# A change to a kernel

A Trainium2 kernel in raw Bass. Each change is traced through the code before it is run; then its result is given, and at the end why.

## The inputs

From the reference program:

~~~python
D_MODEL = 1024
BATCH = 1
SEQ = 1024
DEPTH = 1
RET_HEADS = 4
RET_DK = 64
RET_DV = 128
RET_QK = RET_HEADS * RET_DK
RET_V = RET_HEADS * RET_DV
CHUNK = 128
FOX_HEADS = 8
FOX_DH = 64
FOX_W = FOX_HEADS * FOX_DH
Q_BLOCK = 128
D_FF = -(-8 * D_MODEL // (3 * 256)) * 256
ROPE_BASE = 10000.0
EPS = 1e-6
IN_SIZES = (RET_QK, RET_QK, RET_V, RET_V, FOX_W, FOX_W, FOX_W, FOX_HEADS, D_MODEL, D_MODEL)
IN_COLS = sum(IN_SIZES)
ROPE_THETA = 10000.0
RMS_EPS = 1e-6
NEG_INF = -1e30
MLA_HEADS = 8
MLA_Q_RANK = 256
MLA_KV_RANK = 128
MLA_NOPE_DIM = 64
MLA_ROPE_DIM = 32
MLA_V_DIM = 64
MLA_QK_DIM = MLA_NOPE_DIM + MLA_ROPE_DIM
MLA_WIDTH = MLA_HEADS * MLA_V_DIM
DIL_CONFIGS = ((128, 1), (512, 4), (2048, 16))
DIL_GROUPS = len(DIL_CONFIGS)
DIL_HEADS_PER_GROUP = 8
DIL_HEAD_DIM = 64
DIL_HEADS = DIL_GROUPS * DIL_HEADS_PER_GROUP
DIL_QKV_WIDTH = DIL_HEADS * DIL_HEAD_DIM
DIL_WIDTH = DIL_HEADS_PER_GROUP * DIL_HEAD_DIM
IN_WIDTH = sum(IN_SPLITS)
def setup_inputs(seed=0):
    out = dict(first_inputs(seed))
    for name, value in second_inputs(seed + 1).items():
        if name != "x":
            out[name + "_2"] = value
    return out
def setup_inputs(seed=0):
    import zlib
    import numpy as np
    out = dict(_drawn_inputs(seed))
    spreads = {}
    factors = {'g_mix': 3.223,
     'g_ret_norm': 8.0,
     'g_fox_q': 8.0,
     'g_fox_k': 8.0,
     'g_ffn': 4.223,
     'attn_norm_g_2': 8.0,
     'b_gate_2': 22.437,
     'mla_q_norm_g_2': 8.0,
     'mla_kv_norm_g_2': 8.0,
     'final_norm_g_2': 2.669}
    for name, (base, spread) in spreads.items():
        noise = np.random.default_rng([zlib.crc32(name.encode()), seed]).standard_normal(out[name].shape)
        drawn = base * np.exp(spread * noise) if base else spread * noise
        out[name] = __import__('jax').numpy.asarray(drawn.astype(out[name].dtype))
    for name, factor in factors.items():
        out[name] = (out[name] * factor).astype(out[name].dtype)
    return out
~~~

## The kernel

This version passes the check below. Parts that the changes do not touch are left out, as marked.

~~~python
from contextlib import ExitStack
import numpy as np
import concourse.bass as bass
from concourse import mybir
F32 = mybir.dt.float32
F32R = mybir.dt.float32r
I32 = mybir.dt.int32
ACT = mybir.ActivationFunctionType
ALU = mybir.AluOpType
AX = mybir.AxisListType.X
P = 128
S = 1024
D = 1024
NT = S // P
KT = D // P
HALF = 512
D_FF = 2816
FT = D_FF // P
EPS = 1e-6
NEG = -1e30
RH = 4
MLA_SCALE = 96 ** -0.5
# ... lines 23 to 33 left out
def constants():
    c = np.zeros((P, N_CONST), np.float32)
    def put(name, a):
        at, n = CONST[name]
# ... lines 38 to 51 left out
    scale = np.empty((P, 2 * RH))
# ... lines 53 to 67 left out
def weight_units(w):
    units = []
    def unit(*blocks):
        a = np.concatenate(blocks, 1)
        units.append(np.pad(a, ((0, 0), (0, HALF - a.shape[1]))))
    def rows(a, k, c, n):
        return a[P * k:P * k + P, c:c + n]
    w1, w2 = w["w_in"][0], w["w_in_2"][0]
# ... lines 76 to 97 left out
    for c in range(FT):
        blocks = [rows(w[n][0], k, P * c, P) for n in ("w_gate", "w_up") for k in range(KT)]
        for b in range(0, 16, 4):
            unit(*blocks[b:b + 4])
    plain(w["w_down"][0], FT)
# ... lines 103 to 113 stand in the diff
    for h in range(8):
        blocks = [np.concatenate([rows(w2, k, C2[n] + 512 * g + 64 * h, 64) for n in ("q", "k")], 1)
                  for g in range(3) for k in range(KT)]
        blocks += [rows(w2, k, (C2["z_mla"] if h < 4 else C2["z_dil"]) + P * (h % 4), P) for k in range(KT)]
# ... lines 118 to 124 left out
class Line:
    def __init__(self, sem, steps, loops=False):
        self.sem, self.steps, self.per, self.loops, self.n = sem, steps, len(steps), loops, 0
        self.pos = {s: k + 1 for k, s in enumerate(steps)}
        assert len(self.pos) == self.per, "a step's name is not unique"
    def start(self, eng):
        if self.loops:
            eng.sem_inc(self.sem, self.per)
    def at(self, step, i=0):
        return i * self.per + (self.pos[step] + self.per if self.loops else self.pos[step])
    def did(self, ins, step):
        assert self.steps[self.n % self.per] == step, (step, self.steps[self.n % self.per])
        self.n += 1
        ins.then_inc(self.sem, 1)
    def wait(self, eng, step, i=0):
        eng.wait_ge(self.sem, self.at(step, i))
    def wait_before(self, eng, step, i=0):
        eng.wait_ge(self.sem, self.at(step, i) - self.per)
def flat(*parts):
    out = []
    for x in parts:
        out += [x] if isinstance(x, str) else list(x)
    return out
def build_two_blocks(nc, x, g_mix, b_forget, g_ret, g_fq, g_fk, g_ffn, pos, g_attn, b_gate,
                     g_mq, g_mkv, g_final, consts, stream, out, stop=None, dbg=None):
    root = ExitStack()
    with root:
        def sb(name, shape, dt=F32, scope=root):
            return scope.enter_context(nc.sbuf_tensor(name, shape, dt))
        def sem(name):
            return root.enter_context(nc.semaphore(name))
        def scratch(name, shape):
            return nc.dram_tensor(name, shape, F32, kind="Internal").ap()
# ... lines 158 to 163 left out
        ps = root.enter_context(nc.psum_tensor("ps", [P, 8, HALF], F32))
        raw = sb("raw", [P, 2, HALF])
        wh = sb("wh", [P, 2, HALF], F32R)
        wl = sb("wl", [P, 2, HALF], F32R)
# ... lines 168 to 171 left out
        identr = sb("identr", [P, P], F32R)
# ... lines 173 to 177 left out
        w_hi, w_split, begun = sem("w_hi"), sem("w_split"), sem("units_begun")
# ... lines 179 to 186 left out
        def use_unit(pe, u):
            pe.wait_ge(w_split, u + 3)
        def gemm_tokens(pe, units, n, u0, bank_free, line, steps, xh=hth, xl=htl, ready=None):
            last = units[-1][-1]
            for j, blocks in enumerate(units):
                use_unit(pe, u0 + j)
                for k, c in blocks:
# ... lines 194 to 196 left out
                    for t in range(NT):
                        if first:
                            bank_free(t)
                        for q, (a, b) in enumerate(((xh, wh), (xh, wl), (xl, wh))):
                            ins = nc.tensor.matmul(ps[:, t, 0:n], a[:, k, P * t:P * t + P], b[:, j % 2, c:c + n],
                                                   start=first and q == 0, stop=final and q == 2)
                            if (k, c) == blocks[0] and t == 0 and q == 0:
                                ins.then_inc(begun, 1)
                        if final:
                            line.did(ins, steps[t])
        def gemm_features(pe, blocks, u0, bank_free, line):
            for n, (ah, al, k, bank, first, step) in enumerate(blocks):
# ... lines 209 to 213 left out
                for half in range(2):
                    for q, (w, a) in enumerate(((wh, ah), (wl, ah), (wh, al))):
# ... lines 216 to 218 left out
                        if n % 4 == 0 and half == 0 and q == 0:
                            ins.then_inc(begun, 1)
                if step:
                    line.did(ins, step)
        def feature_step(pe, u, k, bank, line, step, halves=(0, 1)):
# ... lines 224 to 234 left out
        def feature_block(pe, u, bank, line, step, after=None):
# ... lines 236 to 239 left out
        class NormStage:
            def __init__(self, name, scope, gain, final=False, X=None, source=None):
# ... lines 242 to 252 left out
                lo = [[f"lo{t}.{h}" for h in range(2)] if not final else [] for t in range(NT)]
# ... lines 254 to 265 left out
            def act(self, act, tile_ready):
# ... lines 267 to 273 left out
                self.a.did(nc.scalar.activation(self.r[:, 0, :], self.ss[:, 0, :], ACT.Sqrt,
                                                scale=1.0 / D, bias=EPS), "sqrt")
# ... lines 276 to 325 left out
        class Retention:
            def __init__(self, scope):
# ... lines 328 to 367 left out
            def act(self, act):
# ... lines 369 to 399 left out
                a.did(nc.scalar.activation(self.stat[:, 1, :], self.stat[:, 0, :], ACT.Sqrt,
                                           scale=1.0 / 128, bias=EPS), "sqrt")
# ... lines 402 to 416 left out
            def dve(self, dve):
# ... lines 418 to 421 left out
                x1, x2 = z[:, :, :, 0, :], z[:, :, :, 1, :]
                T = [self.T[:, k, :].rearrange("p (t h n) -> p t h n", t=NT, h=8) for k in range(4)]
# ... lines 424 to 440 left out
                for c in range(NT):
# ... lines 442 to 445 left out
                    v.wait(dve, f"mask{c}")
                    v.did(nc.vector.tensor_tensor(self.sl[:], self.sf[:], self.sh[:], ALU.subtract), f"sl{c}")
                    if c < NT - 1:
# ... lines 449 to 456 left out
                        v.wait(dve, f"add{c}")
# ... lines 458 to 480 left out
            def pe(self, pe, u0):
# ... lines 482 to 484 left out
                gemm_tokens(pe, k8, HALF, u0 + 8, lambda t: a.wait(pe, f"z{t}"), p, [f"gv{t}" for t in range(NT)])
# ... lines 486 to 490 left out
                st = dict(h=self.sth, l=self.stl)
# ... lines 492 to 498 left out
                for c in range(NT):
# ... lines 500 to 505 left out
                    if c < NT - 1:
                        operands(c + 1)
                        if c:
                            v.wait(pe, f"add{c - 1}")
# ... lines 510 to 535 left out
        class KeyTile:
            def __init__(self, kt, at, mask=None):
                self.kt, self.at, self.mask = kt, at, mask
        class Unit:
# ... lines 540 to 546 stand in the diff
                N = self.N = self.HEADS * len(units)
                self.units = [units[n % 2] for n in range(N)]
                self.tiles = [(n, j) for n, u in enumerate(self.units) for j in range(len(u.tiles))]
                G = self.n_tiles = len(self.tiles)
                self.first = [self.tiles.index((n, 0)) for n in range(N)]
                self.last = [self.first[n] + len(u.tiles) - 1 for n, u in enumerate(self.units)]
                self.slots = range(start, G + 4)
# ... lines 554 to 563 stand in the diff
                        line += names
                    self.max_uses += self.max_guests(s)
                    for n, t in self.maxima_at(s):
                        steps_p.append(f"mx{n}.{t}")
# ... lines 568 to 580 left out
                self.a, self.v, self.p = (Line(sem(f"{name}_{e}"), x) for e, x in (("act", steps_a), ("dve", steps_v), ("pe", steps_p)))
                self.stored = sem(name + "_stored")
            def at(self, d, s):
                return [h for h in range(self.HEADS) if self.per * h + d == s]
# ... lines 585 to 593 left out
                return [n for n in range(self.N) if s == self.last[n]]
            def alloc(self, scope):
                n = self.name
                self.Vh = sb(n + "_vh", [P, NT, self.HEADS, 65], F32R, scope)
# ... lines 598 to 610 stand in the diff
                    self.max_first(pe)
                else:
                    line, _, step = self.max_uses[k - 1]
                    (self.a if line == "a" else self.v).wait(pe, step)
            def saved(self, eng):
                eng.wait_ge(self.stored, 64)
            def act(self, act):
# ... lines 618 to 630 stand in the diff
                        u = self.units[n]
                        p.wait(act, f"r{n}")
                        a.did(nc.scalar.activation(self.row(n // 2, slice(u.q0, u.q0 + HALF)), ps[0:1, self.MAX, :], ACT.Copy), f"row{n}")
                    for n in self.ended(s - 1):
                        p.wait(act, f"pv{self.last[n]}")
# ... lines 636 to 640 left out
                            v.wait(act, f"on{n}")
                            act.dma_start(heads_dram[self.branch][n // 4], self.OT[:]).then_inc(self.stored, 16)
            def dve(self, dve):
# ... lines 644 to 654 stand in the diff
                        p.wait(dve, "mx%d.%d" % due[-1])
                    for n, t in due:
                        keys, _ = self.units[n].maxima[t]
# ... lines 658 to 663 left out
                    for n in self.ended(s - 3):
# ... lines 665 to 668 left out
                        v.did(nc.vector.tensor_tensor(self.OT[64 * hh:64 * hh + 64, u.q0:u.q0 + HALF], self.OS[0:64, n % 2, :],
                                                      ps[0:64, self.OUT + n % 2, :], ALU.mult), f"on{n}")
            def pe(self, pe, u0):
# ... lines 672 to 683 stand in the diff
                        pairs = self.score_pairs(n // 2, slice(P * kt.kt, P * kt.kt + P), slice(u.q0 + kt.at, u.q0 + HALF))
# ... lines 685 to 691 stand in the diff
                        u, kt, h = self.units[n], self.units[n].tiles[j], n // 2
                        if j == 0:
                            if n >= 2:
                                v.wait(pe, f"on{n - 2}")
                            else:
# ... lines 697 to 703 stand in the diff
                        p.did(nc.tensor.matmul(ps[0:65, o, kt.at:HALF], self.Vh[:, kt.kt, h, :], lo, start=False, stop=final), f"pv{s}")
                    self.pe_prep(pe, s, u0)
                    for m, (n, t) in enumerate(self.maxima_at(s)):
                        u = self.units[n]
                        keys, mask = u.maxima[t]
# ... lines 709 to 735 left out
        class Fox(Streamed):
            MX_AT, ROW_AT, NEWTON = ((-7, -6, -5, -4), (-1, -1, -1, 0)), (-2, 4), 3
            V_BANKS = (0, 1, 6, 7)
            STEPS = (2, 0, 1, 2, 2, 2, 2, 1, 1, 1, 2)
            def __init__(self, scope):
                ts = range(NT)
                self.causal_t = sb("fox_causal_t", [P, P], F32R, scope)
                units = [self.unit(qb) for qb in (1, 0)]
                self.V_ORDER = (2, 3, 0, 1, 4, 5, 6, 7)
                def prep(s):
# ... lines 746 to 770 left out
                self.loaded, self.causal_set, self.fixed = sem("fox_loaded"), sem("fox_causal_set"), sem("fox_fixed")
            def unit(self, qb):
                tiles = [KeyTile(k, max(0, P * (k - 4 * qb)), self.causal_t[:] if k >= 4 * qb else None) for k in range(4 * qb + 4)]
                return Unit(0, HALF * qb, HALF, tiles, [(P * (4 * qb + t + 1), causal_r[:]) for t in range(4)])
# ... lines 775 to 781 left out
            def projected(self):
                return ps[:, self.PROJ:self.PROJ + 2, :].rearrange("p a b -> p (a b)")
            def v_pair(self, T, b):
                return T[:, 2 * b:2 * b + 2, 4:8, 0:64]
            def v_bank(self, b):
                return ps[:, self.V_BANKS[b], :].rearrange("p (t h d) -> p t h d", t=2, h=4)
# ... lines 788 to 795 left out
            def act_first(self, act):
                a, v, p = self.a, self.v, self.p
                act.dma_start(self.bf[:], b_forget[0].partition_broadcast(P)).then_inc(self.loaded, 16)
                for half, g in ((0, g_fq), (1, g_fk)):
                    act.dma_start(self.gcol[64 * half:64 * half + 64, :], g.rearrange("a p -> p a"), allow_slow_non_contiguous=True).then_inc(self.loaded, 16)
# ... lines 801 to 804 left out
                act.wait_ge(self.fixed, 8)
# ... lines 806 to 814 left out
            def act_prep(self, act, s):
                a, v, p = self.a, self.v, self.p
                copy = lambda out, x: nc.scalar.activation(out, x, ACT.Copy)
# ... lines 818 to 937 left out
            def project(self, pe, s, u0):
                a, v, p = self.a, self.v, self.p
                for h in range(self.HEADS):
                    o = s - (-9 if h == 1 else self.per * h - 24)
                    steps = (2,) * 8 if h == 1 else self.STEPS
                    if 0 <= o < len(steps):
                        for n in range(sum(steps[:o]), sum(steps[:o + 1])):
                            if n == 0:
                                if h:
                                    a.wait(pe, f"x.{h - 1}")
                                else:
                                    v.wait(pe, "vl3")
                            feature_step(pe, u0 + (12 + 2 * h if h else 8), n // 2, self.PROJ, p, f"g.{h}", (n % 2,))
# ... lines 951 to 1001 left out
            def __init__(self, name, scope, branches, bias):
                self.bias = bias
                self.br = branches
                self.OTh = sb(name + "_oth", [P, 8, S], F32R, scope)
                self.OTl = sb(name + "_otl", [P, 8, S], F32R, scope)
                self.M = sb(name + "_m", [P, KT, S], F32, scope)
                self.sg = sb(name + "_sg", [P, S], F32, scope)
                self.mm = sb(name + "_mm", [P, S], F32, scope)
                self.bg = sb(name + "_bg", [P, 16], F32, scope)
                self.a = Line(sem(name + "_act"), ["g0", "g1"], loops=True)
                self.v = Line(sem(name + "_dve"), ["m0", "m1", "sum"], loops=True)
                self.p = Line(sem(name + "_pe"), ["a0", "a1", "y0", "y1"], loops=True)
                self.ch, self.cl = sem(name + "_mh"), sem(name + "_ml")
                self.loaded = sem(name + "_loaded")
# ... lines 1016 to 1067 left out
            def __init__(self, scope, merge):
                self.m = merge
                self.R = sb("heads_raw", [P, 8, S], F32, scope)
                self.inn = [sem(f"heads_in{k}") for k in range(8)]
                self.hi, self.lo = sem("heads_hi"), sem("heads_lo")
# ... lines 1073 to 1086 left out
            def __init__(self, scope, merge):
                self.m = merge
                self.R = sb("gate_r", [P, 4, S], F32, scope)
                self.Z = sb("gate_z", [P, 4, S], F32, scope)
                self.inn = [sem(f"gate_in{q}") for q in range(4)]
                self.gated, self.hi, self.lo = sem("gate_gated"), sem("gate_hi"), sem("gate_lo")
# ... lines 1093 to 1114 left out
        class OutProjection:
            def __init__(self, name, norm, merge, source):
                self.norm, self.merge, self.source = norm, merge, source
                self.loaded, self.stored = sem(name + "_loaded"), sem(name + "_stored")
                self.v = Line(sem(name + "_dve"), [f"x{c}.{t}" for c in range(2) for t in range(NT)])
                self.p = Line(sem(name + "_pe"), [f"g{c}.{t}" for c in range(2) for t in range(NT)])
# ... lines 1121 to 1138 left out
        class FeedForward:
            def __init__(self, scope, norm):
                self.norm = norm
                self.FF = sb("ff", [P, FT, S], F32, scope)
                with ExitStack() as over:
                    self.g = sb("ff_gate", [P, 2, HALF * 2], F32, over)
                self.a = Line(sem("up_act"), ["s0", "s1"], loops=True)
                self.v = Line(sem("up_dve"), ["m0", "m1"], loops=True)
                self.p = Line(sem("up_pe"), ["g0", "u0", "g1", "u1"], loops=True)
# ... lines 1148 to 1173 left out
        class Down:
            def __init__(self, scope, ff, x_dram):
                self.ff, self.x_dram = ff, x_dram
                self.fh, self.fl = hth, htl
                self.X = sb("down_x", [P, NT, D], F32, scope)
                self.hi, self.lo, self.kdone = sem("down_hi"), sem("down_lo"), sem("down_kdone")
                self.full, self.added = sem("down_full"), sem("down_added")
                self.loaded, self.stored = sem("down_loaded"), sem("down_stored")
# ... lines 1182 to 1209 left out
            def pe(self, pe, u0):
                def step(i, s, c, first=False, final=False):
# ... lines 1212 to 1239 left out
        def rope(dve, line, i, prefix, x1, x2, cos, sin, t1, t2, loops=True):
# ... lines 1241 to 1251 left out
        class Latent:
            def __init__(self, scope, scope_ct):
# ... lines 1254 to 1265 left out
                self.a = Line(sem("lat_act"), flat("cos", "sin", [f"z{t}" for t in ts], "sq", "sqrt0", "sqrt1", ["th" + x for x in tr]))
                self.v = Line(sem("lat_dve"), flat(
                    "pf", "ang", "r0", "r1", "r2", "r3", "r4", "r5", "r6", "c0", "c1", "c2", "c3",
                    "s0", "s1", "rec", "n0", "n1", "g", "kcopy", rope_steps("k"), ["tl" + x for x in tr]))
                self.p = Line(sem("lat_pe"), flat([f"g{t}" for t in ts], ["tq" + x for x in tr]))
            def act(self, act):
                a, v, p = self.a, self.v, self.p
                act.dma_start(self.pi[:], pos.rearrange("a (t p) -> p (a t)", p=P), allow_slow_non_contiguous=True).then_inc(self.loaded, 16)
                act.dma_start(self.G[:, 0:256], g_mq[0].partition_broadcast(P)).then_inc(self.loaded, 16)
                act.dma_start(self.G[:, 256:384], g_mkv[0].partition_broadcast(P)).then_inc(self.loaded, 16)
# ... lines 1276 to 1290 left out
            def dve(self, dve):
                a, v, p = self.a, self.v, self.p
                ts, tt = nc.vector.tensor_scalar, nc.vector.tensor_tensor
                W = self.w
                dve.wait_ge(self.loaded, 48)
                def chain(ins, step):
                    v.did(ins, step)
                    v.wait(dve, step)
# ... lines 1299 to 1336 left out
            def pe(self, pe, u0):
# ... lines 1338 to 1340 left out
                v.wait(pe, "g")
                for w in range(3):
                    for h in range(2):
                        for t in range(4):
# ... lines 1345 to 1366 stand in the diff
            def score_pairs(self, h, keys, cols):
                b = h % 2
                return ((self.Kh[0:97, b, keys], self.Qh[0:97, b, cols]), (self.Kl[0:96, b, keys], self.Qh[0:96, b, cols]),
# ... lines 1370 to 1379 stand in the diff
                return ps[:, self.v_bank(j, b), :].rearrange("p (t h d) -> p t h d", t=2, h=4)
# ... lines 1381 to 1413 stand in the diff
                    ts(st1[:, :, 64 + 16 * q:80 + 16 * q], rope2[:, 0, :, 32:48], 1.0, None, ALU.mult).then_inc(self.staged, 1)
                for q, f in enumerate((-1.0, 1.0)):
# ... lines 1416 to 1509 stand in the diff
        class Dilated:
            HEADS, SLOTS, RING, LEAD = 8, 10, (2, 3, 0), 2
            PAIRS0 = ((0, 7), (1, 2), (3, 4), (5, 6))
            def __init__(self, scope):
# ... lines 1514 to 1549 left out
                self.a = Line(sem("dil_act"), flat(
# ... lines 1551 to 1554 left out
                self.v = Line(sem("dil_dve"), flat(
# ... lines 1556 to 1558 left out
                self.p = Line(sem("dil_pe"), flat(
# ... lines 1560 to 1565 left out
                self.masks_in, self.masks, self.fixed = sem("dil_masks_in"), sem("dil_masks"), sem("dil_fixed")
# ... lines 1567 to 1594 left out
            def pieces(self, g, tile, at):
                if g == 0:
                    q0, q1 = max(P * tile - 64, 0), min(P * tile + 192, S)
# ... lines 1598 to 1632 left out
            def projected(self, g):
                return ps[:, self.bank(g):self.bank(g) + 2, :].rearrange("p a b -> p (a b)")
# ... lines 1635 to 1755 left out
            def dve(self, dve):
# ... lines 1757 to 1780 left out
                def second(s, g):
# ... lines 1782 to 1784 left out
                    X = self.rotated(s, g)
# ... lines 1786 to 1789 left out
                def low(s, g):
                    a.wait(dve, f"qh{s}.{g}")
                    v.wait(dve, f"add{s}.{g}")
                    R = self.rotated(s, g)
                    v.did(tt(self.G[64:128, g, :], R[0:64, :], self.G[0:64, g, :], ALU.subtract), f"ql{s}.{g}")
                    a.wait(dve, f"kh{s}.{g}")
                    v.did(tt(self.F[0:64, g, :], R[64:128, :], self.F[64:128, g, :], ALU.subtract), f"kl{s}.{g}")
# ... lines 1797 to 1857 left out
            def pe(self, pe, u0):
# ... lines 1859 to 1863 left out
                for b in range(4):
                    T = (self.OS if b < 2 else self.OT)[:].rearrange("p (t n) -> p t n", t=NT)
# ... lines 1866 to 2030 left out
        at = 0
# ... lines 2032 to 2167 left out
def kernel(**inputs):
# ... lines 2169 to 2177 left out
    for name, a in given.items():
        arrays[f"in_{name}_dram"] = a
        args.append(nc.dram_tensor(f"in_{name}_dram", a.shape, _mybir.dt.from_np(a.dtype), kind="ExternalInput").ap())
# ... lines 2181 to 2184 left out
~~~

## The check

Each version is built for the chip and then run in the instruction-level simulator with its race detector on. The run must end, and the outputs must be finite and agree with the reference within bounds. A version can fail by a data race, a semaphore race, a deadlock, NaN or inf, wrong values, a read of memory that it has not written, or a refusal by the build. The simulator fills memory that was never written with NaN and refuses most reads of bytes that still belong to an earlier tile.

## Change 1, to the kernel above

~~~diff
--- before.py
+++ after.py
@@ -103,11 +103,11 @@
     for k in range(KT):
         unit(rows(w2, k, C2["lat"], LAT))
     uq, ukv = w["w_uq_2"][0], w["w_ukv_2"][0]
-    for j in range(2):
-        unit(*[rows(ukv, 0, 128 * h + 64, 64) for h in range(4 * j, 4 * j + 4)])
     for h in range(8):
         c = 96 * h
         unit(*[np.concatenate([rows(uq, k, c, 96), rows(uq, k, c + 80, 16), rows(uq, k, c + 64, 16)], 1) for k in range(2)], rows(ukv, 0, 128 * h, 64))
+        for j in range(2 if h == 0 else 0):
+            unit(*[rows(ukv, 0, 128 * i + 64, 64) for i in range(4 * j, 4 * j + 4)])
     for pair in range(4):
         for k in range(KT):
             unit(*[rows(w2, k, C2["v"] + 512 * g + P * pair, P) for g in range(3)])
@@ -540,7 +540,7 @@
             def __init__(self, hh, q0, width, tiles, maxima):
                 self.hh, self.q0, self.width, self.tiles, self.maxima = hh, q0, width, tiles, maxima
         class Streamed:
-            HEADS, PROJ, MAX, OUT = 8, 2, 4, 6
+            HEADS, PROJ, MAX, OUT, LEAD, RING = 8, 2, 4, 6, 1, 2
             def __init__(self, name, branch, units, start, scale, first, prep):
                 self.name, self.branch, self.of_head, self.scale = name, branch, units, scale
                 self.per = sum(len(u.tiles) for u in units)
@@ -554,10 +554,11 @@
                 steps_a, steps_v, steps_p = (list(x) for x in first)
                 self.max_uses = []
                 for s in self.slots:
-                    if 0 <= s + 1 < G:
-                        steps_p.append(f"st{s + 1}")
-                        steps_a += [f"hi{s + 1}", f"p{s + 1}"]
-                        steps_v.append(f"lo{s + 1}")
+                    g = s + self.LEAD
+                    if 0 <= g < G:
+                        steps_p.append(f"st{g}")
+                        steps_a += [f"hi{g}", f"p{g}"]
+                        steps_v.append(f"lo{g}")
                     if 0 <= s < G:
                         steps_p.append(f"pv{s}")
                     for line, names in zip((steps_a, steps_v, steps_p), prep(s)):
@@ -598,13 +599,13 @@
                 self.Vl = sb(n + "_vl", [P, NT, self.HEADS, 64], F32R, scope)
                 self.nm = sb(n + "_nm", [P, self.N, 4], F32R, scope)
                 self.rinv = sb(n + "_rinv", [P, 2, 4], F32, scope)
-                self.PTh = sb(n + "_pth", [P, 2, HALF], F32R, scope)
-                self.PTl = sb(n + "_ptl", [P, 2, HALF], F32R, scope)
+                self.PTh = sb(n + "_pth", [P, self.RING, HALF], F32R, scope)
+                self.PTl = sb(n + "_ptl", [P, self.RING, HALF], F32R, scope)
                 self.OS = sb(n + "_os", [P, 2, HALF], F32, scope)
                 self.OT = sb(n + "_ot", [P, S], F32, scope)
             def scores(self, g):
                 n, j = self.tiles[g]
-                return ps[:, g % 2, self.units[n].tiles[j].at:HALF]
+                return ps[:, g % self.RING, self.units[n].tiles[j].at:HALF]
             def max_free(self, pe, what):
                 k = [use[1] for use in self.max_uses].index(what)
                 if not k:
@@ -618,13 +619,13 @@
                 a, v, p, G = self.a, self.v, self.p, self.n_tiles
                 self.act_first(act)
                 for s in self.slots:
-                    g = s + 1
+                    g = s + self.LEAD
                     if 0 <= g < G:
                         at = self.units[self.tiles[g][0]].tiles[self.tiles[g][1]].at
                         p.wait(act, f"st{g}")
-                        if g >= 2:
-                            p.wait(act, f"pv{g - 2}")
-                        a.did(nc.scalar.activation(self.PTh[:, g % 2, at:HALF], self.scores(g), ACT.Exp, scale=self.scale), f"hi{g}")
+                        if g >= self.RING:
+                            p.wait(act, f"pv{g - self.RING}")
+                        a.did(nc.scalar.activation(self.PTh[:, g % self.RING, at:HALF], self.scores(g), ACT.Exp, scale=self.scale), f"hi{g}")
                         a.did(nc.scalar.activation(self.scores(g), self.scores(g), ACT.Exp, scale=self.scale), f"p{g}")
                     self.act_prep(act, s)
                     for n in self.rows_at(s):
@@ -644,11 +645,11 @@
                 a, v, p, G = self.a, self.v, self.p, self.n_tiles
                 self.dve_first(dve)
                 for s in self.slots:
-                    g = s + 1
+                    g = s + self.LEAD
                     if 0 <= g < G:
                         at = self.units[self.tiles[g][0]].tiles[self.tiles[g][1]].at
                         a.wait(dve, f"p{g}")
-                        v.did(nc.vector.tensor_tensor(self.PTl[:, g % 2, at:HALF], self.scores(g), self.PTh[:, g % 2, at:HALF], ALU.subtract), f"lo{g}")
+                        v.did(nc.vector.tensor_tensor(self.PTl[:, g % self.RING, at:HALF], self.scores(g), self.PTh[:, g % self.RING, at:HALF], ALU.subtract), f"lo{g}")
                     self.dve_prep(dve, s)
                     due = self.maxima_at(s)
                     if due:
@@ -672,12 +673,12 @@
                 a, v, p, G = self.a, self.v, self.p, self.n_tiles
                 self.pe_first(pe, u0)
                 for s in self.slots:
-                    g = s + 1
+                    g = s + self.LEAD
                     if 0 <= g < G:
                         n, j = self.tiles[g]
                         u, kt = self.units[n], self.units[n].tiles[j]
-                        if g >= 2:
-                            v.wait(pe, f"lo{g - 2}")
+                        if g >= self.RING:
+                            v.wait(pe, f"lo{g - self.RING}")
                         if j == 0:
                             a.wait(pe, f"row{n}")
                             self.scores_first(pe, n)
@@ -685,7 +686,7 @@
                         for q, (m, r) in enumerate(pairs):
                             ins = nc.tensor.matmul(self.scores(g), m, r, start=q == 0, stop=q == len(pairs) - 1)
                         if kt.mask is not None:
-                            ins = nc.tensor.matmul(ps[:, g % 2, kt.at:kt.at + P], identr[:], kt.mask, start=False, stop=True, skip_group_check=True)
+                            ins = nc.tensor.matmul(ps[:, g % self.RING, kt.at:kt.at + P], identr[:], kt.mask, start=False, stop=True, skip_group_check=True)
                         p.did(ins, f"st{g}")
                     if 0 <= s < G:
                         n, j = self.tiles[s]
@@ -697,7 +698,7 @@
                                 self.out_first(pe, n)
                         v.wait(pe, f"lo{s}")
                         final = j == len(u.tiles) - 1
-                        hi, lo = self.PTh[:, s % 2, kt.at:HALF], self.PTl[:, s % 2, kt.at:HALF]
+                        hi, lo = self.PTh[:, s % self.RING, kt.at:HALF], self.PTl[:, s % self.RING, kt.at:HALF]
                         o = self.OUT + n % 2
                         nc.tensor.matmul(ps[0:65, o, kt.at:HALF], self.Vh[:, kt.kt, h, :], hi, start=j == 0, stop=False)
                         nc.tensor.matmul(ps[0:64, o, kt.at:HALF], self.Vl[:, kt.kt, h, :], hi, start=False, stop=False)
@@ -1345,22 +1346,23 @@
                             ins = nc.tensor.transpose(ps[:, 2 * w + h, P * t:P * t + P], self.J[:, 4 * h + t, P * w:P * w + P], ident[:])
                         p.did(ins, f"tq{w}.{h}")
         class Latents(Streamed):
-            MX_AT, ROW_AT = ((-7, -6, -5, -4), (0, 1, 2, 3)), (-2, 5)
+            LEAD, RING, PROJ = 2, 3, 3
+            MX_AT, ROW_AT = ((-7, -6, -5, -4), (1, 2, 3, 4)), (-3, 5)
             def __init__(self, scope, lat):
                 self.lat = lat
                 units = [Unit(0, HALF * qb, HALF, [KeyTile(k, 0) for k in range(NT)], [(S, None)] * 4) for qb in range(2)]
                 def prep(s):
-                    at = lambda step, d: [f"{step}.{h}" for h in self.at(d, s)]
-                    return (flat(at("qn", -12), at("qp", -10), at("kh", -8)),
-                            flat(at("t1", -12), at("t2", -12), at("x", -11), at("ql0", -11), at("ql1", -10), at("kl", -8)),
-                            flat(at("q", -13), at("k", -9)))
-                w = [f"{j}.{b}" for j in range(2) for b in range(4)]
-                super().__init__("mla", 2, units, -16, MLA_SCALE,
-                                 (flat(["w" + x for x in w], "tb", "kp0", "kp1"), flat(["wl" + x for x in w], "kq0", "kq1"), ["v0", "v1", "tt", "tk"]), prep)
+                    at = lambda d, *steps: [f"{step}.{h}" for h in self.at(d, s) for step in steps]
+                    four = lambda slot, step: [f"{step}.{b}" for b in range(4)] if s == slot else []
+                    return (flat(four(-18, "w0"), at(-17, "qn0", "qp0"), at(-11, "qn1"), at(-9, "qp1", "kh0"), at(-8, "kh1"), four(-6, "w1")),
+                            flat(at(-19, "ta0", "tb0"), four(-18, "wl0"), at(-18, "x0"), at(-17, "ql0"), at(-16, "qm0"),
+                                 at(-11, "ta1", "tb1"), at(-10, "x1", "ql1"), at(-9, "qm1", "kl0"), at(-8, "kl1"), four(-6, "wl1")),
+                            flat(at(-20, "q0"), ["tt", "tk"] if s == -20 else [], ["v0"] if s == -19 else [], at(-16, "q1"), at(-9, "k0"), at(-8, "k1"), ["v1"] if s == -7 else []))
+                super().__init__("mla", 2, units, -20, MLA_SCALE, (["tb", "kp0", "kp1"], ["kq0", "kq1"], []), prep)
                 self.alloc(scope)
                 f = lambda name: sb("mla_" + name, [P, 2, S], F32R, scope)
                 self.Qh, self.Ql, self.Kh, self.Kl = f("qh"), f("ql"), f("kh"), f("kl")
-                self.TB, self.T = sb("mla_tb", [P, S], F32, scope), sb("mla_t", [P, S], F32, scope)
+                self.TB, self.T = sb("mla_tb", [P, S], F32, scope), sb("mla_t", [P, HALF], F32, scope)
                 self.fixed, self.staged = sem("mla_fixed"), sem("mla_staged")
             def row(self, h, cols):
                 return self.Qh[96:97, h % 2, cols]
@@ -1370,10 +1372,8 @@
                         (self.Kh[0:96, b, keys], self.Ql[0:96, b, cols]))
             def max_pair(self, h, q, k):
                 return self.Qh[0:96, h % 2, q], self.Kh[0:96, h % 2, k]
-            def projected(self, a, b):
-                return ps[a:b, self.PROJ:self.PROJ + 2, :].rearrange("p a b -> p (a b)")
             def v_bank(self, j, b):
-                return (4, 5, 6, 7)[b] if j == 0 else (2, 3, 0, 1)[b]
+                return (0, 1, 2, 6 + j)[b]
             def v_pair(self, T, j, b):
                 return T[:, 2 * b:2 * b + 2, 4 * j:4 * j + 4, 0:64]
             def v_made(self, j, b):
@@ -1381,33 +1381,44 @@
             def act_first(self, act):
                 a, v, p = self.a, self.v, self.p
                 act.wait_ge(self.fixed, 2)
-                for j in range(2):
-                    p.wait(act, f"v{j}")
-                    for b in range(4):
-                        a.did(nc.scalar.activation(self.v_pair(self.Vh, j, b), self.v_made(j, b), ACT.Copy), f"w{j}.{b}")
                 p.wait(act, "tk")
                 a.did(nc.scalar.activation(self.TB[64:128, :], ps[64:128, 4:6, :].rearrange("p a b -> p (a b)"), ACT.Copy), "tb")
                 for b in range(2):
                     a.did(nc.scalar.activation(self.Kh[64:96, b, :], ps[64:96, 6:8, :].rearrange("p a b -> p (a b)"), ACT.Copy), f"kp{b}")
             def act_prep(self, act, s):
                 a, v, p = self.a, self.v, self.p
-                for h in self.at(-12, s):
-                    p.wait(act, f"q.{h}")
+                copy = lambda out, x: nc.scalar.activation(out, x, ACT.Copy)
+                cols = (slice(0, HALF), slice(HALF, S))
+                if s == -18:
+                    p.wait(act, "v0")
+                    for b in range(4):
+                        a.did(copy(self.v_pair(self.Vh, 0, b), self.v_made(0, b)), f"w0.{b}")
+                for h in self.at(-17, s):
+                    p.wait(act, f"q0.{h}")
                     if h >= 2:
                         p.wait(act, f"st{self.per * h - 17}")
-                    a.did(nc.scalar.activation(self.Qh[0:64, h % 2, :], self.projected(0, 64), ACT.Copy), f"qn.{h}")
-                for h in self.at(-10, s):
-                    v.wait(act, f"x.{h}")
-                    a.did(nc.scalar.activation(self.Qh[64:96, h % 2, :], self.T[64:96, :], ACT.Copy), f"qp.{h}")
+                    a.did(copy(self.Qh[0:64, h % 2, cols[0]], ps[0:64, self.PROJ, :]), f"qn0.{h}")
+                    v.wait(act, f"x0.{h}")
+                    a.did(copy(self.Qh[64:96, h % 2, cols[0]], self.T[64:96, :]), f"qp0.{h}")
+                for h in self.at(-11, s):
+                    p.wait(act, f"q1.{h}")
+                    a.did(copy(self.Qh[0:64, h % 2, cols[1]], ps[0:64, self.PROJ, :]), f"qn1.{h}")
+                for h in self.at(-9, s):
+                    v.wait(act, f"x1.{h}")
+                    a.did(copy(self.Qh[64:96, h % 2, cols[1]], self.T[64:96, :]), f"qp1.{h}")
+                    p.wait(act, f"k0.{h}")
+                    a.did(copy(self.Kh[0:64, h % 2, cols[0]], ps[0:64, self.PROJ, :]), f"kh0.{h}")
                 for h in self.at(-8, s):
-                    p.wait(act, f"k.{h}")
-                    a.did(nc.scalar.activation(self.Kh[0:64, h % 2, :], self.projected(0, 64), ACT.Copy), f"kh.{h}")
+                    p.wait(act, f"k1.{h}")
+                    a.did(copy(self.Kh[0:64, h % 2, cols[1]], ps[0:64, self.PROJ, :]), f"kh1.{h}")
+                if s == -6:
+                    p.wait(act, "v1")
+                    for b in range(4):
+                        a.did(copy(self.v_pair(self.Vh, 1, b), self.v_made(1, b)), f"w1.{b}")
             def dve_first(self, dve):
                 a, v, p = self.a, self.v, self.p
                 tt, ts = nc.vector.tensor_tensor, nc.vector.tensor_scalar
                 st1, st2 = self.OS[:].rearrange("p a b -> p (a b)").rearrange("p (t n) -> p t n", t=NT), self.OT[:].rearrange("p (t n) -> p t n", t=NT)
-                nc.vector.memset(self.Kh[96:97, :, :].bitcast(F32), 1.0).then_inc(self.fixed, 1)
-                nc.vector.memset(self.Vh[:, :, :, 64].bitcast(F32), 1.0).then_inc(self.fixed, 1)
                 nc.vector.memset(st1[:, :, 0:64], 0.0).then_inc(self.staged, 1)
                 nc.vector.memset(st2, 0.0).then_inc(self.staged, 1)
                 for q in range(2):
@@ -1416,94 +1427,131 @@
                     ts(st1[:, :, 96 + 16 * q:112 + 16 * q], rope2[:, 1, :, 32:48], f, None, ALU.mult).then_inc(self.staged, 1)
                 dve.wait_ge(self.staged, 6)
                 nc.vector.tensor_copy(st2[:, :, 64:96], kpe[:]).then_inc(self.staged, 1)
-                for j in range(2):
-                    for b in range(4):
-                        a.wait(dve, f"w{j}.{b}")
-                        v.did(tt(self.v_pair(self.Vl, j, b), self.v_made(j, b), self.v_pair(self.Vh, j, b), ALU.subtract), f"wl{j}.{b}")
+                nc.vector.memset(self.Kh[96:97, :, :].bitcast(F32), 1.0).then_inc(self.fixed, 1)
+                nc.vector.memset(self.Vh[:, :, :, 64].bitcast(F32), 1.0).then_inc(self.fixed, 1)
                 a.wait(dve, "kp1")
                 for b in range(2):
                     v.did(tt(self.Kl[64:96, b, :], ps[64:96, 6:8, :].rearrange("p a b -> p (a b)"), self.Kh[64:96, b, :], ALU.subtract), f"kq{b}")
             def dve_prep(self, dve, s):
                 a, v, p = self.a, self.v, self.p
                 tt = nc.vector.tensor_tensor
-                for h in self.at(-12, s):
-                    b = h % 2
-                    p.wait(dve, f"q.{h}")
-                    if h >= 2:
-                        p.wait(dve, f"st{self.per * h - 17}")
-                    v.did(tt(self.projected(64, 96), self.projected(64, 96), self.TB[64:96, :], ALU.mult), f"t1.{h}")
-                    v.did(tt(self.T[64:96, :], self.projected(96, 128), self.TB[96:128, :], ALU.mult), f"t2.{h}")
+                cols = (slice(0, HALF), slice(HALF, S))
+                nope, pe_, rot, T = ps[0:64, self.PROJ, :], ps[64:96, self.PROJ, :], ps[96:128, self.PROJ, :], self.T[64:96, :]
+                def products(h, n):
+                    p.wait(dve, f"q{n}.{h}")
+                    if n == 0:
+                        a.wait(dve, "tb")
+                    v.did(tt(pe_, pe_, self.TB[64:96, cols[n]], ALU.mult), f"ta{n}.{h}")
+                    v.did(tt(T, rot, self.TB[96:128, cols[n]], ALU.mult), f"tb{n}.{h}")
+                def total(h, n):
+                    v.wait(dve, f"tb{n}.{h}")
+                    v.did(tt(T, pe_, T, ALU.add), f"x{n}.{h}")
+                def low(h, n):
+                    a.wait(dve, f"qn{n}.{h}")
+                    v.did(tt(self.Ql[0:64, h % 2, cols[n]], nope, self.Qh[0:64, h % 2, cols[n]], ALU.subtract), f"ql{n}.{h}")
+                def low_rotated(h, n):
+                    a.wait(dve, f"qp{n}.{h}")
+                    v.did(tt(self.Ql[64:96, h % 2, cols[n]], T, self.Qh[64:96, h % 2, cols[n]], ALU.subtract), f"qm{n}.{h}")
+                def low_keys(h, n):
+                    a.wait(dve, f"kh{n}.{h}")
+                    v.did(tt(self.Kl[0:64, h % 2, cols[n]], nope, self.Kh[0:64, h % 2, cols[n]], ALU.subtract), f"kl{n}.{h}")
+                def values(j):
+                    for b in range(4):
+                        a.wait(dve, f"w{j}.{b}")
+                        v.did(tt(self.v_pair(self.Vl, j, b), self.v_made(j, b), self.v_pair(self.Vh, j, b), ALU.subtract), f"wl{j}.{b}")
+                for h in self.at(-19, s):
+                    products(h, 0)
+                if s == -18:
+                    values(0)
+                for h in self.at(-18, s):
+                    total(h, 0)
+                for h in self.at(-17, s):
+                    low(h, 0)
+                for h in self.at(-16, s):
+                    low_rotated(h, 0)
                 for h in self.at(-11, s):
-                    b = h % 2
-                    v.wait(dve, f"t2.{h}")
-                    v.did(tt(self.T[64:96, :], self.projected(64, 96), self.T[64:96, :], ALU.add), f"x.{h}")
-                    a.wait(dve, f"qn.{h}")
-                    v.did(tt(self.Ql[0:64, b, :], self.projected(0, 64), self.Qh[0:64, b, :], ALU.subtract), f"ql0.{h}")
+                    products(h, 1)
                 for h in self.at(-10, s):
-                    b = h % 2
-                    a.wait(dve, f"qp.{h}")
-                    v.did(tt(self.Ql[64:96, b, :], self.T[64:96, :], self.Qh[64:96, b, :], ALU.subtract), f"ql1.{h}")
+                    total(h, 1)
+                    low(h, 1)
+                for h in self.at(-9, s):
+                    low_rotated(h, 1)
+                    low_keys(h, 0)
                 for h in self.at(-8, s):
-                    a.wait(dve, f"kh.{h}")
-                    v.did(tt(self.Kl[0:64, h % 2, :], self.projected(0, 64), self.Kh[0:64, h % 2, :], ALU.subtract), f"kl.{h}")
+                    low_keys(h, 1)
+                if s == -6:
+                    values(1)
             def pe_first(self, pe, u0):
-                a, v, p = self.a, self.v, self.p
+                pass
+            def unit_of(self, h):
+                return h + 2 if h else 0
+            def project(self, u, begins, c, width, ks, half):
                 C = dict(h=self.lat.CTh, l=self.lat.CTl)
                 W = dict(h=wh, l=wl)
-                for j in range(2):
-                    use_unit(pe, u0 + j)
-                    for t in range(NT):
-                        for q, (m, r) in enumerate((("h", "h"), ("h", "l"), ("l", "h"))):
-                            ins = nc.tensor.matmul(ps[:, self.v_bank(j, t // 2), 256 * (t % 2):256 * (t % 2) + 256], C[m][:, 2, P * t:P * t + P], W[r][:, j, 0:256],
-                                                   start=q == 0 and t % 2 == 0, stop=q == 2, skip_group_check=True)
-                            if t == 0 and q == 0:
-                                ins.then_inc(begun, 1)
-                    p.did(ins, f"v{j}")
+                for k in ks:
+                    for q, (m, r) in enumerate((("h", "h"), ("l", "h"), ("h", "l"))):
+                        ins = nc.tensor.matmul(ps[0:width, self.PROJ, :], W[m][:, u % 2, c + P * (k % 2):c + P * (k % 2) + width],
+                                               C[r][:, k, HALF * half:HALF * half + HALF], start=k == ks[0] and q == 0, stop=k == ks[-1] and q == 2)
+                        if begins and k == ks[0] and q == 0:
+                            ins.then_inc(begun, 1)
+                return ins
+            def tables(self, pe):
                 pe.wait_ge(self.staged, 7)
-                v.wait(pe, "wl0.3")
                 for T, bank, step in ((self.OS[:].rearrange("p a b -> p (a b)"), 4, "tt"), (self.OT[:], 6, "tk")):
                     for t in range(NT):
                         ins = nc.tensor.transpose(ps[:, bank + t // 4, P * (t % 4):P * (t % 4) + P], T[:, P * t:P * t + P], ident[:])
-                    p.did(ins, step)
-                pe.wait_ge(self.fixed, 2)
-            def project(self, u, c, width, halves):
+                    self.p.did(ins, step)
+            def values(self, pe, u0, j):
                 C = dict(h=self.lat.CTh, l=self.lat.CTl)
                 W = dict(h=wh, l=wl)
-                for k, half in halves:
-                    for q, (m, r) in enumerate((("h", "h"), ("l", "h"), ("h", "l"))):
-                        ins = nc.tensor.matmul(ps[0:width, self.PROJ + half, :], W[m][:, u % 2, c + P * (k % 2):c + P * (k % 2) + width],
-                                               C[r][:, k, HALF * half:HALF * half + HALF], start=k != 1 and q == 0, stop=k != 0 and q == 2)
-                        if k == 0 and half == 0 and q == 0:
+                use_unit(pe, u0 + 1 + j)
+                for t in range(NT):
+                    if t == 6 and j == 0:
+                        self.v.wait(pe, "kq1")
+                    elif t == 0 and j == 1:
+                        self.v.wait(pe, "wl0.3")
+                    for q, (m, r) in enumerate((("h", "h"), ("h", "l"), ("l", "h"))):
+                        ins = nc.tensor.matmul(ps[:, self.v_bank(j, t // 2), 256 * (t % 2):256 * (t % 2) + 256], C[m][:, 2, P * t:P * t + P], W[r][:, (1 + j) % 2, 0:256],
+                                               start=q == 0 and t % 2 == 0, stop=q == 2, skip_group_check=True)
+                        if t == 0 and q == 0 and j == 1:
                             ins.then_inc(begun, 1)
-                return ins
+                self.p.did(ins, f"v{j}")
             def pe_prep(self, pe, s, u0):
                 a, v, p = self.a, self.v, self.p
-                for n, d in enumerate((-16, -15, -14, -13)):
-                    for h in self.at(d, s):
-                        if n == 0:
-                            v.wait(pe, f"kl.{h - 1}" if h else "wl1.1")
-                            use_unit(pe, u0 + 2 + h)
-                        ins = self.project(h, 0, P, ((n // 2, n % 2),))
-                        if n == 3:
-                            p.did(ins, f"q.{h}")
-                for n, d in enumerate((-10, -9)):
-                    for h in self.at(d, s):
-                        if n == 0:
-                            v.wait(pe, f"ql0.{h}")
-                        ins = self.project(h, 2 * P, 64, ((2, n),))
-                        if n == 1:
-                            p.did(ins, f"k.{h}")
+                for h in self.at(-20, s):
+                    if h:
+                        v.wait(pe, f"kl1.{h - 1}")
+                    use_unit(pe, u0 + self.unit_of(h))
+                    p.did(self.project(self.unit_of(h), True, 0, P, (0, 1), 0), f"q0.{h}")
+                if s == -20:
+                    self.tables(pe)
+                if s == -19:
+                    self.values(pe, u0, 0)
+                for h in self.at(-16, s):
+                    v.wait(pe, f"ql0.{h}")
+                    p.did(self.project(self.unit_of(h), False, 0, P, (0, 1), 1), f"q1.{h}")
+                for h in self.at(-9, s):
+                    v.wait(pe, f"ql1.{h}")
+                    p.did(self.project(self.unit_of(h), False, 2 * P, 64, (2,), 0), f"k0.{h}")
+                for h in self.at(-8, s):
+                    v.wait(pe, f"kl0.{h}")
+                    p.did(self.project(self.unit_of(h), False, 2 * P, 64, (2,), 1), f"k1.{h}")
+                    if h == 0:
+                        p.wait(pe, "k1.0")
+                        pe.sem_inc(begun, 1)
+                if s == -7:
+                    self.values(pe, u0, 1)
             def max_first(self, pe):
                 self.a.wait(pe, "tb")
             def max_operands(self, pe, h):
-                self.a.wait(pe, f"kh.{h}")
+                self.a.wait(pe, f"kh1.{h}")
             def scores_first(self, pe, n):
                 if n == 0:
                     self.v.wait(pe, "wl1.3")
                 if n % 2 == 0:
-                    self.v.wait(pe, f"kl.{n // 2}")
+                    self.v.wait(pe, f"kl1.{n // 2}")
             def out_first(self, pe, n):
-                self.v.wait(pe, "kq1")
+                self.v.wait(pe, "wl1.3")
         class Slot:
             def __init__(self, g, tiles, c0, c1, mask):
                 self.g, self.tiles, self.c0, self.c1, self.mask = g, tiles, c0, c1, mask
~~~

### Trace

1. Hunks in order.
- `weight_units`: the two value units move behind head 0's unit: u0+0 head 0, u0+1 and u0+2 values, u0+2+h head h≥1.
- `Streamed`: `LEAD, RING = 1, 2` replace literals in steps, `PTh`/`PTl`, `scores` and three engine loops. Fox's numbers are unchanged.
- `Latents`: LEAD 2, RING 3 (banks 0-2), PROJ 3 (one bank), new `MX_AT`/`ROW_AT`, start -20, `T` is [P, 512], `v_bank` (0,1,2,6+j).
- ACT: value copies move to slots -18 and -6; q and k copies go by halves.
- DVE: `fixed` memsets move later; helpers by halves.
- PE: `pe_first` emptied (its waits `wl0.3`, `fixed` 2 go); `tables`, `values`, new `begun` increments.

2. Step names, per = 16. In slot s, `at(d)` gives h with 16h+d = s. PE list: q0, tt, tk, v0, q1, k0, k1, v1; the code matches. At s=-4, `at(-20)` gives h=1 alone. ACT at -9: qp1, kh0. DVE at -18: wl0.*, x0; at -10: x1, ql1; at -9: qm1, kl0. All follow the lists, so the assert in `did` holds. Head 7 ends at slot 104, within G+4 = 132.

3. Weight ring. `use_unit` waits `w_split >= u+3`; the producer is left out. Two slots and `begun` on a unit's first matmul indicate that begun of unit u frees the slot of u-1. Increments: head 0 at q0.0; unit 1 after `p.wait(pe, "k1.0")`; unit 2 at `t == 0 and q == 0 and j == 1`; heads 1-7 one each: 10 for 10 units.
Unit 2 takes slot 0, which head 0 reads until k1.0; the delayed `sem_inc` follows that completion. Unit 3 takes slot 1, last read by v0. Slots: `(1+j)%2` is 1, 0; `unit_of(h)%2` is h%2, the earlier parity. Unit 1 at -19 needs only begun of unit 0. u0's parity is unchanged. No cycle forms here.

4. Bank 3, head 0.
- q0.0 writes it at -20. DVE ta0/tb0 wait q0 and "tb".
- ACT qn0.0 reads partitions 0:64 after w0.3. DVE's bank 3 accesses then are 64:128, other quadrants; the Trainium skill, "PSUM — Partial Sum Buffer", states that different quadrants of one bank run clean.
- q1 waits ql0, which waited qn0 and follows x0; the DVE queue is FIFO and counts on one semaphore.
- k0 waits ql1 (after x1); k1 waits kl0; q0.h waits kl1.(h-1).
- `start` at ks[0] opens each group.
Each overwrite has its wait.

5. `T`. x0 waits tb0; qp0 waits x0; qm0 waits qp0. tb1 at -11 overwrites T: ACT's read qp0 was awaited by DVE at -16. Is DVE's own read qm0 finished? products(h,1) waits q1.h, which waited ql0 only; qm0 is later. For head 0 the DVE stream runs qm0.0, slots -15 to -12 (no scores, prep empty), ta1.0, tb1.0. ta1 lies between, and the engine is FIFO. Yet no semaphore wait on qm0 precedes tb1: a same-engine write after read. The old code's t2.h was chained via kl.(h-1) → q.h. For h≥1, slot 16h-16 holds qm0 after lo of g=16h-14; later slots wait p{g}, whose st{g} waited lo{g-3}; by slot 16h-12, st(16h-10) has waited lo(16h-13), issued after qm0. Closed for h≥1.
For h=0: maxima for n=0 start at first+MX_AT = -7, so nothing in slots -15 to -12 observes DVE. PE's q1.0 waited ql0.0; ACT "qn1" is not awaited until -10. So qm0.0 (reads T[64:96]) and tb1.0 (writes T[64:96]) are ordered by queue order alone. In time, PE's q1.0 takes six matmuls after ql0, and ta1.0 intervenes; the Trainium skill, "VectorE: DVE Perf Modes", says a next op starts only after the pipe empties and names only read-after-write as unsafe. This stands as a possible detector finding, not a certain one.
tb0.(h+1) against qm1.h: q0.(h+1) waited kl1.h, later than qm1.h. Closed.

6. Tables and values, banks 4-7. `tables` waits `staged` 7, writes 4,5 and 6,7. The dropped `wl0.3` wait guarded values that now come later. v0 writes banks 0,1,2, then 6 at t=6 behind `kq1`, which waited kp1. ACT w0 reads after v0; DVE wl0.b waits w0.b, and ACT has moved to another bank. v1 at -7 uses 0,1,2,7 and waits wl0.3, which follows kq1. Bank 4 as MAX: `max_first` waits "tb". The first scores wait wl1.3, freeing banks 0-2; `out_first` waits wl1.3 for 6 and 7, later than wl0.3. Ordered throughout.

7. `fixed`. PE no longer waits it, but ACT waits `fixed` 2 before "tb", and PE waits kh1.0 and row0 later. No cycle: the memsets precede `a.wait(dve, "kp1")`. `OS`/`OT` staging is read by tt/tk long before later writes, which chain through pv.

8. Q and K buffer reuse, h=2, buffer 0. Head 0 tiles 0-15; st15 is issued at slot 13. qn0.2 at slot 15 waits `st{32-17}` = st15. Head 0's maxima precede it on PE. DVE lost its st wait; ql0.2 waits qn0.2, qm0.2 waits qp0.2, so it is inherited. Later K copies follow on ACT. At slot 15 ACT has already waited st17.

9. Rows and maxima, read as offsets from first[n]; `maxima_at` and `rows_at` are left out. n=0: maxima -7..-4, row -3; st0 is issued at s=-2 and waits row0, emitted in slot -3. With offsets from the head start, n=1 has maxima 1..4, row 5, st8 at slot 6. Maxima at 16h-7 need kh1.h from slot 16h-8 and Qh columns 0:512 from -17; n odd needs qp1 at -9, before kh1 on ACT. Scores read Ql via `kl1`, after qm1. Maxima of head h+1 at 9..12 and its row matmul near 13 do not meet n=1's at 1..5.

10. Deadlock at the start. PE slot -7: v1, then mx0.0. ACT w1 at -6 waits v1; DVE wl1 at -6 follows the slot -7 max. PE -2 waits wl1.3. Slot -4: q0.1 waits kl1.0 (slot -8) and unit 3 (begun at -7). Steady state: PE slot 16h-9 waits ql1 from DVE slot -10; slot -8 waits kl0 from slot -9, whose kh0 follows ACT hi(s+2) needing st(s+2) and pv(s-1), both issued earlier. DVE ta1 at -11 needs q1 from -16. Ring: hi{g} waits pv{g-3}, st{g} waits lo{g-3}. Last trip g=127 at s=125. All waits point backwards.

11. Space and operands. PTh/PTl grow 4 KiB, T shrinks 2 KiB; the total cannot be formed. Each DVE op has at most one PSUM input; qm's two SBUF inputs both start at partition 64.

12. Weighing. Banks, weight ring and step order close on printed waits. The open item is T in step 5 for head 0: qm0.0 against tb1.0, held by DVE queue order with ta1.0 between, with no semaphore. The tightest closed access is unit 2 overwriting slot 0, closed by `p.wait(pe, "k1.0")`. The old code took care to chain such reuse and this pair occurs on every schedule with no chain, so a reported data race is forecast slightly ahead of a pass.

Verdict before the run: it fails with a data race (chance of passing: 42 in 100).

### Result

The version failed with a data race.

~~~text
RaceCondition: Single-core race (core 0)
WRITE(mla_t) without proper synchronization with prior op READ(mla_t) which is DVE instruction #718, but this WRITE is only synchronized with DVE instructions through #717.
Prior Instruction I-4576 : DVE TensorTensor wait:S[mla_act]>=9 out=[dt.float32r@mla_ql_set+131072:[[2048, 32], [1, 512]]] in=[dt.float32@mla_t_set+32768:[[512, 32], [1, 512]], dt.float32r@mla_qh_set+131072:[[2048, 32], [1, 512]]] op=AluOpType.subtract  update:S[mla_dve]++1
Current Instruction I-4579 : DVE TensorTensor out=[dt.float32@mla_t_set+32768:[[512, 32], [1, 512]]] in=[dt.float32@ps_set+394752:[[4096, 32], [1, 512]], dt.float32@mla_tb_set+98816:[[1024, 32], [1, 512]]] op=AluOpType.mult  update:S[mla_dve]++1
~~~

## Trying a fix

Step 5 found this. The prior READ, DVE #718, is I-4576, `qm0.0`: `mla_act` >= 9 counts `tb`, `kp0`, `kp1`, four `w0` steps, `qn0.0` and `qp0.0`. I-4579 is `tb1.0`, synchronized through #717 only. It needs a wait on `qm0`.

~~~diff
--- before.py
+++ after.py
@@ -1443,4 +1443,6 @@
                         a.wait(dve, "tb")
                     v.did(tt(pe_, pe_, self.TB[64:96, cols[n]], ALU.mult), f"ta{n}.{h}")
+                    if n == 1:
+                        v.wait(dve, f"qm0.{h}")
                     v.did(tt(T, rot, self.TB[96:128, cols[n]], ALU.mult), f"tb{n}.{h}")
                 def total(h, n):
~~~

The wait orders `tb1.h` after the read in `qm0.h`, which the same queue issued five slots earlier, so it adds no cycle and changes no step count. The other overwrite of `T`, `tb0` of the next head, is already behind `kl1`, which follows `qm1`. The remaining risk is a fault that this one hid, in the left-out schedule of rows and maxima or in the left-out weight producer. The printed waits close elsewhere, so a pass is favoured. Chance of passing: 77 in 100.

The patched version passed the check.

The run confirms that the message named the missing order: with `v.wait(dve, f"qm0.{h}")` the check passes, though the patched version was not run on a chip. The patch cures the fault for the check. It gives up no part of the change, and `ta1` may still be issued before the wait. For h≥1 step 5 found the pair already ordered, so there the wait repeats that order. The code shows no other place to mend.

## Why change 1 failed

The rule comes from the message: a VectorE write that, like `tb1.0`, does not itself read the bytes it overwrites needs a wait or an explicit drain between it and an earlier VectorE read of the same bytes, even on one engine. In the kernel before the change the `T` write waited on `q.{h}`, which PE issued after `kl.{h - 1}`, later than the read in `ql1.{h - 1}`. A chip is likely unharmed: the Trainium skill, "PSUM — Partial Sum Buffer", calls the VectorE queue strict FIFO.

On a chip. Only the checker objects to this; by the code and the pages no harm to the result on a chip follows (not run).

The trace in hindsight. The forecast was right, and step 5 decided it by the right pair. The message settles its doubt: the detector does not accept DVE queue order.

Step 5's closure for h≥1 recounts correctly too: `lo(16h-13)` is issued in slot 16h-15, after `qm0`, and `st(16h-10)` waited for it. Step 5's account of the Vector page leaves out that page's exception, that a next op which is not held starts earlier. Step 9's opening reading, "offsets from first[n]", cannot hold for odd n: `row1` would fall in slot 13, while `st8` waits for it at slot 6. Its second reading, from the head start, fits.

Step 3 inferred the weight producer from left-out lines. Steps 9 and 10, and step 5's claim that no maxima fall in slots -15 to -12, rested on the left-out `maxima_at` and `rows_at`. The patched version passed, so the check found no second fault behind the first.

To carry over. When a change shrinks a scratch buffer so that two halves reuse it, follow the semaphore chain from each overwrite back to the last read, same-engine reads included. Check the first trip separately, where the steady-state waits that cover later trips have not begun.
